# Two-layer transformer with NSA attention, differential attention and four FFNs

A Trainium2 kernel in raw Bass, and a series of changes to it. Each change is traced through the code, then its result is given.

The kernel runs nine stages over 256 tokens, held as two tiles of 128. SP loads weights into four slots, Activation and DVE split fp32 values into a high and a low part, and the tensor engine multiplies the parts into PSUM. PSUM is four banks of `acc`, two of `trb` for transposes and two of `aux`. In differential attention each job goes through `scores` on the tensor engine, `maxima` on DVE, `exps` on Activation, `join_maps` on DVE, then a transpose and `diff_values` on the tensor engine. The engines run their own streams, and counting semaphores such as `score_full`, `exp_done` and `maps_joined` order them.

## The inputs

The reference program's inputs, by name, type and shape:

~~~text
x: float32 [1, 256, 1024]
ffn1_w_gate: float32 [2, 1024, 2816]
ffn1_w_up: float32 [2, 1024, 2816]
ffn1_w_down: float32 [2, 2816, 1024]
ffn2_w_gate: float32 [2, 1024, 2816]
ffn2_w_up: float32 [2, 1024, 2816]
ffn2_w_down: float32 [2, 2816, 1024]
ln_g: float32 [2, 3, 1024]
ln_b: float32 [2, 3, 1024]
a_w_in: float32 [1, 1024, 1840]
a_cmp_pos_k: float32 [1, 32, 64]
a_cmp_w1_k: float32 [1, 2048, 128]
a_cmp_b1_k: float32 [1, 128]
a_cmp_w2_k: float32 [1, 128, 64]
a_cmp_pos_v: float32 [1, 32, 64]
a_cmp_w1_v: float32 [1, 2048, 128]
a_cmp_b1_v: float32 [1, 128]
a_cmp_w2_v: float32 [1, 128, 64]
a_w_out: float32 [1, 1024, 1024]
b_w_kv_shared: float32 [1024, 2048]
b_w_q: float32 [1, 1024, 1024]
b_lambda_q1: float32 [1, 64]
b_lambda_k1: float32 [1, 64]
b_lambda_q2: float32 [1, 64]
b_lambda_k2: float32 [1, 64]
b_subln_g: float32 [1, 128]
b_w_out: float32 [1, 1024, 1024]
~~~

## The kernel

This version passes the check below. Parts that the changes do not touch are left out, as marked.

~~~python
from contextlib import ExitStack
import concourse.bass as bass
from concourse import mybir
F32 = mybir.dt.float32
F32R = mybir.dt.float32r
BF16 = mybir.dt.bfloat16
ALU = mybir.AluOpType
ACT = mybir.ActivationFunctionType
AX = mybir.AxisListType
P = 128
SEQ, D, FF, DEPTH = 256, 1024, 2816, 2
TOKS = SEQ // P
KT = D // P
FT = FF // P
NSA_HEADS, NSA_GROUPS, DH = 16, 2, 64
CMP_BLOCK, CMP_STRIDE, HID = 32, 16, 128
N_CMP = (SEQ - CMP_BLOCK) // CMP_STRIDE + 1
SLC_BLOCK, SLC_TOPK, WINDOW = 64, 16, 512
DIFF_HEADS, DIFF_V = 8, 128
ROT = DH // 4
KV_COLS = 6 * NSA_GROUPS * DH + 3 * NSA_HEADS
ALPHA = (2 * DEPTH) ** 0.25
EPS = 1e-5
NEG = -1e30
LAMBDA_INIT = 0.8 - 0.6 * 0.7408182206817179
assert SEQ // SLC_BLOCK <= SLC_TOPK and SEQ <= WINDOW
assert TOKS == 2 and KT == 8
C_COS, C_SIN, C_CMP, C_ANY, C_HEAD, C_COLS = 0, 32, 64, 96, 98, 106
KC, VC, KS, VS, KW, VW, GT = 0, 128, 256, 384, 512, 640, 768
SLOTS = 4
UNIT = 2048
G_FULL = FF // 512
HALF = FF - 512 * G_FULL
UNITS_GU = 4 * G_FULL + 2
UNITS_DOWN = FT // 2
UNITS_FFN = UNITS_GU + UNITS_DOWN
DOWN_GROUPS = [[0, 1, 2], [3, 4, 5, 6], [7, 8, 9, 10]]
assert HALF == 256 and DOWN_GROUPS[-1][-1] == UNITS_DOWN - 1
STAGES = ["ffn0", "nsa_in", "nsa_out", "ffn1", "kv", "ffn2", "diff_q", "diff_out", "ffn3"]
STAGE_UNITS = {"nsa_in": 8, "nsa_out": 4, "kv": 8, "diff_q": 4, "diff_out": 4}
STAGE_UNITS.update({f"ffn{i}": UNITS_FFN for i in range(4)})
NORM_OF = {"ffn0": 0, "nsa_out": 1, "ffn1": 2, "ffn2": 3, "diff_out": 4, "ffn3": 5}
# ... lines 43 to 52 left out
NSA_JOBS, NSA_TURNS = attention_jobs(NSA_HEADS // 2)
DIFF_JOBS, DIFF_TURNS = attention_jobs(DIFF_HEADS // 2)
TILE0_DONE = {"nsa": (14, 15), "diff": (7, 9)}
DIFF_NORM_STEP = {0: 6, 1: 8, 2: 12}
DIFF_OUT_STEPS = {10: (0,), 11: (1,), 12: (2, 3), 13: (4,)}
LATE_PARTS = {"nsa": {6: (0,), 9: (1,), 11: (2,), 13: (3,)}, "diff": {2: (0,), 3: (2,), 4: (1,), 5: (3,)}}
def job_steps(jobs):
    for i in range(len(jobs) + 3):
        yield i, i < len(jobs), 0 <= i - 2 < len(jobs), i - 3
def ends_turn(jobs, j, turn):
    return j >= 0 and jobs[j][3] and jobs[j][0] == turn
def jobs_through(jobs, turn):
    return sum(job[0] <= turn for job in jobs)
# ... lines 66 to 78 left out
    def pair(*name):
        turn.extend([(*name, 0), (*name, 1)])
    def four(*name):
        turn.extend([(*name, part) for part in range(4)])
# ... lines 83 to 123 left out
UNIT_OF, FILL_OF, TURN_OF, SPLIT_OF = count_events()
def units_through(stage, g):
    if stage.startswith("ffn"):
        in_stage = min(4 * (g + 1), UNITS_GU) if g <= G_FULL else UNITS_FFN
    else:
        in_stage = 4 * (g + 1)
    return UNIT_OF[stage] + in_stage
TILE0_FILLS = {(s, g): e // TOKS + 1 for (s, g, tok), e in FILL_OF.items() if tok == 0}
N_UNITS = UNIT_OF["ffn3"] + UNITS_FFN
# ... lines 133 to 142 left out
def build_program(nc, x_in, const, squares_in, w_gates, w_ups, w_downs, ln_g, ln_b, w_in, w_out_a,
                  cmp_pos, cmp_w1, cmp_b1, cmp_w2, w_kv, w_q, lambdas, subln_g, w_out_b, out):
    with ExitStack() as ctx:
        def sb(name, shape, dt=F32, scope=ctx):
            return scope.enter_context(nc.sbuf_tensor(name, shape, dt))
        def sem(name):
            return ctx.enter_context(nc.semaphore(name))
# ... lines 150 to 215 left out
        def flat(t):
            return t[:].rearrange("p a b -> p (a b)")
# ... lines 218 to 225 left out
        acc = ctx.enter_context(nc.psum_tensor("acc", [P, 4, 512], F32))
        trb = ctx.enter_context(nc.psum_tensor("trb", [P, 2, 512], F32))
        aux = ctx.enter_context(nc.psum_tensor("aux", [P, 2, 512], F32))
# ... lines 229 to 286 left out
        def weights(buf, n):
            k, c = unit_shape(n)
            return buf[:, n % SLOTS, 0:k * c].rearrange("p (k c) -> p k c", k=k)
        def rows(w, r0, k, c0, c):
            return w[r0:r0 + k * P, c0:c0 + c].rearrange("(k p) c -> p k c", p=P)
        def bc(ap, *shape):
            return ap.broadcast_to(list(shape))
        def filled(eng, stage, g, tok):
            if tok == 0:
                eng.wait_ge(tile0_full, TILE0_FILLS[stage, g])
            else:
                eng.wait_ge(unit_used, units_through(stage, g))
        block = ctx.enter_context(nc.Block())
        @block.sync
        def _(sp):
            def load_x(tok):
                sp.dma_start(x[:, tok, :], x_in[tok * P:(tok + 1) * P, :]).then_inc(x_landed[tok], 16)
# ... lines 304 to 330 left out
            def load_columns(stage, w, chunks):
                n = UNIT_OF[stage]
                for c0, c in chunks:
                    for half in range(2):
                        load(n, rows(w, half * 512, 4, c0, c))
                        n += 1
            def load_rows(stage, w):
                for j in range(KT // 2):
                    load(UNIT_OF[stage] + j, rows(w, 2 * P * j, 2, 0, D))
# ... lines 340 to 347 left out
            load_ffn("ffn3")
            sp.wait_ge(x_ready, 2 * len(NORM_OF) - 1)
            sp.dma_start(out[0:P, :], x[:, 0, :]).then_inc(out_done, 16)
            for half in range(2):
# ... lines 352 to 356 left out
        def _(pool):
            step = [0]
            def link(ins):
                step[0] += 1
                ins.then_inc(pool_step, 1)
                pool.wait_ge(pool_step, step[0])
# ... lines 363 to 368 left out
            def load_norm(k):
                if k:
                    pool.wait_ge(x_ready, 2 * k)
                if k in (1, 4):
                    kind, jobs = ("nsa", NSA_JOBS) if k == 1 else ("diff", DIFF_JOBS)
                    pool.wait_ge(tr_full, TURN_OF["p", kind, len(jobs) - 1] + 1)
                for j, w in enumerate((ln_g, ln_b)):
                    pool.dma_start(norm_gb[:, j, :], w[k].partition_broadcast(P)).then_inc(norm_in, 16)
# ... lines 377 to 402 left out
            def split_units(n0, n1):
                for n in range(n0, n1):
                    split_unit(n)
            def heads_of(v, tok, c0, heads):
                return v[:, tok, c0:c0 + heads * DH].rearrange("p (h d) -> p h d", d=DH)
# ... lines 408 to 449 left out
            def diff_root(k):
                pool.wait_ge(rms_ready, k + 1)
                pool.tensor_tensor(rms[:, 2, k, :], rms[:, 1, k, :], half_pow[:], ALU.pow).then_inc(rms_pow, 1)
# ... lines 453 to 466 left out
        def _(act):
# ... lines 468 to 473 left out
            def split_units(n0, n1):
                for n in range(n0, min(n1, N_UNITS)):
                    split_unit(n, n % SLOTS, 16 * (n // SLOTS + 1), n - SLOTS + 1 if n >= SLOTS else None)
            def high_part(name, dst):
                act.wait_ge(tr_full, TURN_OF[name] + 1)
                act.activation(dst, trb[:, TURN_OF[name] % 2].rearrange("p (k c) -> p k c", c=P), ACT.Copy).then_inc(
                    tr_hi, 1)
            def copy_turned(name, dst):
                t = TURN_OF[name]
                act.wait_ge(tr_full, t + 1)
                act.activation(dst, trb[:, t % 2].rearrange("p (k c) -> p k c", c=P), ACT.Copy).then_inc(
                    tr_free[t % 2], 1)
            def copy_heads(name, tok, part, dst):
                copy_turned((*name, tok, part), dst[:, 4 * part:4 * part + 4, tok * P:(tok + 1) * P])
            def split_beside(k):
                act.wait_ge(rope_done, k + 1)
                dst, src = beside[k][:, :, 0, :], rotated[k]
                if len(src.shape) == 4:
                    for m in range(2):
                        ins = act.activation(dst[:, 2 * m:2 * m + 2], src[:, m], ACT.Copy)
                else:
                    ins = act.activation(dst, src, ACT.Copy)
                ins.then_inc(beside_hi, 1)
            def x_high(of, tok, parts=range(2)):
                for part in parts:
                    high_part(("x", of, tok, part), xt_hi[:, 4 * part:4 * part + 4, tok * P:(tok + 1) * P])
            def ffn_stage(stage, pending):
                n0, e0, t0 = UNIT_OF[stage], FILL_OF[stage, 0, 0], TURN_OF["h", stage, 0, 0]
                pending()
                def silu(tok, c):
                    act.activation(sil[:, tok, 0:c], acc[:, 2 * tok, 0:c], ACT.Silu).then_inc(silu_done, 1)
                def h_high(t, bank, g, tok, k):
                    act.wait_ge(tr_full, t + 1)
                    act.activation(ht_hi[:, bass.ds(4 * g, k), tok * P:(tok + 1) * P],
                                   trb[:, bank, 0:k * P].rearrange("p (k c) -> p k c", c=P),
                                   ACT.Copy).then_inc(tr_hi, 1)
                with act.Fori(0, G_FULL - 1) as g:
# ... lines 511 to 515 left out
                            act.wait_ge(unit_used, 4 * g + (n0 + 4))
                            silu(1, 512)
                        split_unit(n, n % SLOTS, g * 16 + 16 * (n // SLOTS + 1), g * 4 + (n - SLOTS + 1))
                    h_high(2 * g + t0, t0 % 2, g, 0, 4)
                    h_high(2 * g + (t0 + 1), (t0 + 1) % 2, g, 1, 4)
                for g in (G_FULL - 1, G_FULL):
                    c = 512 if g < G_FULL else HALF
                    filled(act, stage, g, 0)
                    silu(0, c)
                    n = n0 + 4 * (g + 1)
                    split_units(n, n + c // 128 - 1)
                    if g == G_FULL:
                        h_high(t0 + 2 * g, t0 % 2, g, 0, c // P)
                    filled(act, stage, g, 1)
                    silu(1, c)
                    split_units(n + c // 128 - 1, n + c // 128)
                    for tok in range(TOKS):
                        if tok or g < G_FULL:
                            h_high(t0 + 2 * g + tok, (t0 + tok) % 2, g, tok, c // P)
                split_units(n0 + UNITS_GU + 4, n0 + UNITS_FFN + 2)
                if stage != "ffn3":
                    x_high(stage, 0)
                split_units(n0 + UNITS_FFN + 2, n0 + UNITS_FFN + 4)
            def exps(kind, jobs, i, base):
                _, tok, heads, _ = jobs[i]
                width = P * (tok + 1)
                bank = diff_bank[i] if kind == "diff" else score_bank[i % 3]
                act.wait_ge(max_ready, base + i + 1)
                if i >= 3:
                    act.wait_ge(tr_full, TURN_OF["p", kind, i - 3] + 1)
                k = 0
                for h in heads:
                    for m in range(2):
                        ins = act.activation(probs[:, i % 3, k * width:(k + 1) * width],
                                             bank[:, k * width:(k + 1) * width], ACT.Exp,
                                             bias=neg_max[:, i % 3, k:k + 1],
                                             accum_out=sums[:, tok, m, h:h + 1])
                        k += 1
                ins.then_inc(exp_done, 1)
            def copy_p(kind, j):
                copy_turned(("p", kind, j), turned_probs[:, j % 2].rearrange("p (k c) -> p k c", c=P))
            def copy_joined(j):
                t = TURN_OF["p", "diff", j]
                act.wait_ge(tr_full, t + 1)
                act.activation(turned_probs[:, j % 2, 0:2 * P], trb[:, t % 2, 0:2 * P], ACT.Copy).then_inc(
                    tr_free[t % 2], 1)
            def squares_of(turn):
                act.wait_ge(turn_full, len(NSA_TURNS) + turn + 1)
                for k in range(4):
                    ins = act.activation(branch[0][:, k * DIFF_V:(k + 1) * DIFF_V],
                                         acc[:, 2 + turn % 2, k * DIFF_V:(k + 1) * DIFF_V], ACT.Square,
                                         accum_out=rms[:, 0, turn, k:k + 1])
                ins.then_inc(squares_summed, 1)
            def split_parts(n, parts):
                slot, (k, c) = n % SLOTS, unit_shape(n)
                act.wait_ge(raw_in[slot], 16 * (n // SLOTS + 1))
                act.wait_ge(unit_used, n - SLOTS + 1)
                for q in parts:
                    part = slice(q * k * c // 4, (q + 1) * k * c // 4)
                    ins = act.activation(w_hi[:, slot, part], raw[:, slot, part], ACT.Copy)
                if q == 3:
                    ins.then_inc(hi_ready, 1)
            split_units(0, 1)
            x_high("start", 0)
            split_units(1, 4)
            ffn_stage("ffn0", lambda: x_high("start", 1))
            n0 = UNIT_OF["nsa_in"]
            x_high("ffn0", 1)
# ... lines 584 to 597 left out
            for tok in range(TOKS):
                ins = act.activation(gate[:, tok, :], kv_a[:, tok, GT:GT + 48], ACT.Exp, scale=-1.0)
            ins.then_inc(gate_exp, 1)
            for part in range(4):
                copy_heads(("qr", "nsa"), 0, part, nqs)
            def compressed_exp(tok):
                act.wait_ge(cs_shifted, tok + 1)
                act.activation(cs[:, tok], cs[:, tok], ACT.Exp).then_inc(cexp_done, 1)
            compressed_exp(0)
            for i, sc, tr, pv in job_steps(NSA_JOBS):
                if tr:
                    copy_p("nsa", i - 2)
                for part in LATE_PARTS["nsa"].get(i, ()):
                    copy_heads(("qr", "nsa"), 1, part, nqs)
                if sc:
                    exps("nsa", NSA_JOBS, i, 0)
                if i == 1:
                    compressed_exp(1)
# ... lines 616 to 633 left out
            act.wait_ge(lam_sum, 1)
            act.activation(lam[:, 0:2], lam[:, 0:2], ACT.Exp).then_inc(lam_exp, 1)
            split_units(n0 + 4, n0 + 5)
            for part in (0, 2):
# ... lines 638 to 648 left out
            for i, sc, tr, pv in job_steps(DIFF_JOBS):
                if sc:
                    exps("diff", DIFF_JOBS, i, len(NSA_JOBS))
                if tr:
                    copy_joined(i - 2)
                if i > 3:
                    for part in LATE_PARTS["diff"].get(i, ()):
                        copy_heads(("qr", "diff"), 1, part, dqs)
                if pv >= 0 and DIFF_JOBS[pv][3]:
                    squares_of(DIFF_JOBS[pv][0])
                if i in TILE0_DONE["diff"]:
# ... lines 660 to 667 left out
        def _(dve):
            step = [0]
            def link(ins):
                step[0] += 1
                ins.then_inc(dve_step, 1)
                dve.wait_ge(dve_step, step[0])
            def split_unit(n, slot, ready):
                dve.wait_ge(hi_ready, ready)
                k, c = unit_shape(n)
                dve.tensor_tensor(w_lo[:, slot, 0:k * c], raw[:, slot, 0:k * c],
                                  w_hi[:, slot, 0:k * c].bitcast(F32), ALU.subtract).then_inc(lo_ready, 1)
            def split_units(n0, n1):
                for n in range(n0, min(n1, N_UNITS)):
                    split_unit(n, n % SLOTS, n + 1)
            def low_part(name, hi, lo):
                t = TURN_OF[name]
                dve.wait_ge(tr_hi, SPLIT_OF[name] + 1)
                dve.tensor_tensor(lo, trb[:, t % 2].rearrange("p (k c) -> p k c", c=P), hi.bitcast(F32),
                                  ALU.subtract).then_inc(tr_free[t % 2], 1)
            def x_low(of, tok, parts=range(2)):
                for part in parts:
                    at = slice(4 * part, 4 * part + 4), slice(tok * P, (tok + 1) * P)
                    low_part(("x", of, tok, part), xt_hi[:, at[0], at[1]], xt_lo[:, at[0], at[1]])
            def split_beside(k):
                dve.wait_ge(beside_hi, k + 1)
                hi, lo, src = beside[k][:, :, 0, :], beside[k][:, :, 1, :], rotated[k]
                if len(src.shape) == 4:
                    for m in range(2):
                        ins = dve.tensor_tensor(lo[:, 2 * m:2 * m + 2], src[:, m],
                                                hi[:, 2 * m:2 * m + 2].bitcast(F32), ALU.subtract)
                else:
                    ins = dve.tensor_tensor(lo, src, hi.bitcast(F32), ALU.subtract)
                ins.then_inc(beside_ready, 1)
            def copy_turned(name, dst, k=4):
                t = TURN_OF[name]
                dve.wait_ge(tr_full, t + 1)
                dve.tensor_copy(dst, trb[:, t % 2].rearrange("p (k c) -> p k c", k=k)).then_inc(tr_free[t % 2], 1)
            def norm(stage, tok):
                k = NORM_OF[stage]
                group = G_FULL + 1 if stage.startswith("ffn") else 0
                e = FILL_OF[stage, group, tok]
                filled(dve, stage, group, tok)
# ... lines 710 to 724 left out
            def ffn_stage(stage, pending):
# ... lines 726 to 729 left out
                def gated(i, tok, c):
                    dve.wait_ge(silu_done, i + 1)
                    dve.scalar_tensor_tensor(h_nat[:, tok, 0:c], sil[:, tok, 0:c], 0.5, acc[:, 2 * tok + 1, 0:c],
                                             ALU.mult, ALU.mult).then_inc(acc_free, 1)
                def h_low(s, bank, g, tok, k):
                    dve.wait_ge(tr_hi, s + 1)
                    dve.tensor_tensor(ht_lo[:, bass.ds(4 * g, k), tok * P:(tok + 1) * P],
                                      trb[:, bank, 0:k * P].rearrange("p (k c) -> p k c", c=P),
                                      ht_hi[:, bass.ds(4 * g, k), tok * P:(tok + 1) * P].bitcast(F32),
                                      ALU.subtract).then_inc(tr_free[bank], 1)
                with dve.Fori(0, G_FULL - 1) as g:
                    gated(2 * g + i0, 0, 512)
# ... lines 742 to 795 left out
            def out_stage(stage):
# ... lines 797 to 802 left out
                split_units(n + 3, n + 4)
            def maxima(jobs, i, base, bank):
                _, tok, heads, _ = jobs[i]
                maps = 2 * len(heads)
# ... lines 807 to 846 left out
            def queries_out(tok):
                filled(dve, "nsa_in", 1, tok)
                dve.tensor_scalar(nq[:, tok, :], acc[:, 2 * tok:2 * tok + 2].rearrange("p a c -> p (a c)"),
                                  DH ** -0.5, None, ALU.mult).then_inc(acc_free, 1)
            def copy_queries(tok):
                for part in range(2):
                    copy_turned(("q", tok, part), nqt[:, 4 * part:4 * part + 4, tok * P:(tok + 1) * P])
# ... lines 854 to 892 left out
            def nsa_mix(turn):
                tok, g = NSA_TURNS[turn]
                h0 = g * 8
                heads = slice(h0, h0 + 8)
                dve.wait_ge(exp_done, jobs_through(NSA_JOBS, turn))
                link(dve.reciprocal(share[:, :, 0:8], sums[:, tok, :, heads]))
                link(dve.tensor_tensor(share[:, :, 0:8], share[:, :, 0:8],
# ... lines 900 to 903 left out
                parts = [(aux[:, 1], csum[:, tok, heads]), (acc[:, 2], share[:, 0, 0:8]), (acc[:, 3], share[:, 1, 0:8])]
                for j, (to, (bank, f)) in enumerate(zip(dst, parts)):
                    if j == 0:
                        dve.wait_ge(cmp_out, turn + 1)
                    if j == 1:
                        dve.wait_ge(turn_full, turn + 1)
                    ins = dve.tensor_tensor(to, bank.rearrange("p (h d) -> p h d", d=DH),
                                            bc(f.unsqueeze(2), P, 8, DH), ALU.mult)
                ins.then_inc(turn_read, 1)
# ... lines 913 to 915 left out
            compressed_shift(0)
            for i, sc, tr, pv in job_steps(NSA_JOBS):
                if sc:
                    maxima(NSA_JOBS, i, 0, score_bank[i % 3])
                if i == 0:
                    copy_queries(1)
# ... lines 922 to 926 left out
                if i in (4, 5):
                    compressed_share(i - 4)
                if pv >= 0 and NSA_JOBS[pv][3]:
                    nsa_mix(NSA_JOBS[pv][0])
                if i in TILE0_DONE["nsa"]:
                    x_low("nsa_o", 0, [TILE0_DONE["nsa"].index(i)])
# ... lines 933 to 954 left out
            def diff_queries_out(tok):
                filled(dve, "diff_q", 0, tok)
                dve.wait_ge(beside_ready, 5 + tok)
                dve.tensor_scalar(dq[:, tok, :], acc[:, 2 * tok:2 * tok + 2].rearrange("p a c -> p (a c)"),
                                  DH ** -0.5, None, ALU.mult).then_inc(acc_free, 1)
# ... lines 960 to 964 left out
            def copy_heads(name, tok, part, dst):
                copy_turned((name, "diff", tok, part), dst[:, 4 * part:4 * part + 4, tok * P:(tok + 1) * P])
# ... lines 967 to 969 left out
                for q in parts:
                    part = slice(q * k * c // 4, (q + 1) * k * c // 4)
                    ins = dve.tensor_tensor(w_lo[:, slot, part], raw[:, slot, part], w_hi[:, slot, part].bitcast(F32),
                                            ALU.subtract)
                if q == 3:
                    ins.then_inc(lo_ready, 1)
            split_parts(n0 + 4, (0, 1))
            copy_heads("kr", 0, 1, dks[:, 0])
            split_parts(n0 + 4, (2, 3))
            copy_heads("kr", 0, 3, dks[:, 0])
            split_beside(6)
            copy_heads("kr", 1, 1, dks[:, 0])
            copy_heads("kr", 1, 3, dks[:, 0])
            split_parts(n0 + 5, (0,))
            copy_heads("ks", 0, 1, dks[:, 1])
            split_parts(n0 + 5, (1,))
            copy_heads("ks", 0, 3, dks[:, 1])
            copy_heads("ks", 1, 1, dks[:, 1])
            copy_heads("ks", 1, 3, dks[:, 1])
            diff_queries_out(1)
            for part in (1, 3):
                copy_heads("qr", 0, part, dqs)
            split_parts(n0 + 5, (2, 3))
            def join_maps(i):
                _, tok, heads, _ = DIFF_JOBS[i]
                width = P * (tok + 1)
                hs = slice(heads[0], heads[-1] + 1)
                dve.wait_ge(exp_done, len(NSA_JOBS) + i + 1)
                link(dve.reciprocal(share[:, 1, hs], sums[:, tok, 1, hs]))
                link(dve.scalar_tensor_tensor(share[:, 0, hs], sums[:, tok, 0, hs], lam[:, 3:4], share[:, 1, hs],
                                              ALU.mult, ALU.mult))
                for k, h in enumerate(heads):
                    first = probs[:, i % 3, 2 * k * width:(2 * k + 1) * width]
                    second = probs[:, i % 3][:, (2 * k + 1) * width:(2 * k + 2) * width]
                    ins = dve.scalar_tensor_tensor(first, second, share[:, 0, h:h + 1], first, ALU.mult, ALU.add)
                ins.then_inc(maps_joined, 1)
            def diff_sums(turn):
                tok, g = DIFF_TURNS[turn]
                first_sums = sums[:, tok, 0, 4 * g:4 * g + 4]
                link(dve.scalar_tensor_tensor(rms[:, 1, turn, :], first_sums, EPS, first_sums, ALU.mult, ALU.mult))
                dve.wait_ge(squares_summed, turn + 1)
                dve.scalar_tensor_tensor(rms[:, 1, turn, :], rms[:, 0, turn, :], 1.0 / DIFF_V, rms[:, 1, turn, :],
                                         ALU.mult, ALU.add).then_inc(rms_ready, 1)
            def diff_norm(turn):
                tok, g = DIFF_TURNS[turn]
                o, to = acc[:, 2 + turn % 2], dq[:, tok, g * 512:(g + 1) * 512]
                dve.wait_ge(rms_pow, turn + 1)
                for k in range(4):
                    at = slice(k * DIFF_V, (k + 1) * DIFF_V)
                    ins = dve.scalar_tensor_tensor(to[:, at], o[:, at], rms[:, 2, turn, k:k + 1], sub_g[:], ALU.mult,
                                                   ALU.mult)
                ins.then_inc(turn_mixed, 1)
            for i, sc, tr, pv in job_steps(DIFF_JOBS):
                if sc:
                    maxima(DIFF_JOBS, i, len(NSA_JOBS), diff_bank[i])
                if i == 0:
                    split_beside(7)
                if i and i - 1 < len(DIFF_JOBS):
                    join_maps(i - 1)
                if i <= 3:
                    for part in LATE_PARTS["diff"].get(i, ()):
                        copy_heads("qr", 1, part, dqs)
                for turn in range(len(DIFF_TURNS) - 1):
                    if i == DIFF_NORM_STEP[turn]:
                        diff_norm(turn)
                if pv >= 0 and DIFF_JOBS[pv][3]:
                    diff_sums(DIFF_JOBS[pv][0])
                if i in TILE0_DONE["diff"]:
                    x_low("diff_o", 0, [TILE0_DONE["diff"].index(i)])
            diff_norm(len(DIFF_TURNS) - 1)
            x_low("diff_o", 1)
            out_stage("diff_out")
            ffn_stage("ffn3", lambda: x_low("diff_out", 1))
        @block.tensor
        def _(pe):
            def three(out_ap, s_hi, s_lo, hi, lo, first, last):
                pe.matmul(out_ap, s_hi, hi, start=first, stop=False)
                pe.matmul(out_ap, s_hi, lo, start=False, stop=False)
                return pe.matmul(out_ap, s_lo, hi, start=False, stop=last)
            def columns_unit(n, j, tok, inner=None):
                hi, lo = weights(w_hi, n), weights(w_lo, n)
                cols = hi.shape[2]
                for k in range(4):
                    if inner and k in inner:
                        inner[k]()
                    kt = 4 * (j % 2) + k
# ... lines 1056 to 1077 left out
            def run_units(tok, n0, js, emit, ready=None, between=None, inner=None):
                for pos, j in enumerate(js):
                    n = n0 + j
                    if between and pos in between:
                        between[pos]()
                    if tok == 0:
                        pe.wait_ge(lo_ready, n + 1 if ready is None else ready + pos)
                    ins = emit(n, j, tok, inner[pos]) if inner and pos in inner else emit(n, j, tok)
                    if tok == 1:
                        ins.then_inc(unit_used, 1)
                return ins
            def turn_blocks(t, bank, blocks, wait):
                if wait is not None:
                    pe.wait_ge(tr_free[bank], wait)
                for j, b in enumerate(blocks):
                    ins = pe.transpose(trb[:, bank, j * P:(j + 1) * P], b, ident)
                ins.then_inc(tr_full, 1)
            def turn(name, blocks):
                t = TURN_OF[name]
                turn_blocks(t, t % 2, blocks, t // 2 if t >= 2 else None)
            def turn_wide(name, src, parts=range(2)):
                for part in parts:
                    turn((*name, part), [src[:, (4 * part + j) * P:(4 * part + j + 1) * P] for j in range(4)])
            def turn_x(stage, tok):
                pe.wait_ge(x_ready, 2 * NORM_OF[stage] + tok + 1)
                turn_wide(("x", stage, tok), x[:, tok, :])
            def copied(*name):
                t = TURN_OF[name]
                pe.wait_ge(tr_free[t % 2], t // 2 + 1)
            def open_acc(e):
                if e >= 2:
                    pe.wait_ge(acc_free, e - 1)
            def finish(tok, ins):
                if tok == 0:
                    ins.then_inc(tile0_full, 1)
# ... lines 1113 to 1118 left out
            def ffn_stage(stage, turn_rest, operand, next_x):
                n0, e0, t0 = UNIT_OF[stage], FILL_OF[stage, 0, 0], TURN_OF["h", stage, 0, 0]
                def turn_h(g, tok, k):
                    pe.wait_ge(acc_free, 2 * g + (e0 + tok + 1))
                    turn_blocks(None, (t0 + tok) % 2, [h_nat[:, tok, j * P:(j + 1) * P] for j in range(k)],
                                g + (t0 + tok) // 2)
# ... lines 1125 to 1147 left out
                for i, js in enumerate(DOWN_GROUPS):
                    if i == len(DOWN_GROUPS) - 1:
                        for tok in range(TOKS):
                            copied("h", stage, G_FULL, tok)
                    ins = run_units(0, n0 + UNITS_GU, js, emit, between={
                        len(js) - 1: lambda: turn_h(G_FULL, 1, 2)}
                        if i == 0 else None)
                    if i == len(DOWN_GROUPS) - 1:
                        finish(0, ins)
                    if i == 0:
                        open_acc(e + 1)
                    if stage == "ffn3" and i == len(DOWN_GROUPS) - 1:
                        for half in range(2):
                            for j in js:
# ... lines 1162 to 1167 left out
                    ins = run_units(1, n0 + UNITS_GU, js, emit, between={
                        3: lambda: turn_x(stage, 0)} if next_x and i == len(DOWN_GROUPS) - 1 else None)
                    if i == len(DOWN_GROUPS) - 1:
                        finish(1, ins)
            def nsa_out_stage():
                n0, e = UNIT_OF["nsa_out"], FILL_OF["nsa_out", 0, 0]
                emit = rows_unit(xt_hi, xt_lo, KT)
                def turn_o():
                    pe.wait_ge(turn_mixed, len(NSA_TURNS))
                    turn_wide(("x", "nsa_o", 1), nq[:, 1, :])
                pe.wait_ge(exp_done, len(NSA_JOBS))
                group(0, e, n0, range(4), emit, {3: turn_o}, ("x", "nsa_o", 0))
                group(1, e + 1, n0, range(4), emit, {3: lambda: turn_x("nsa_out", 0)}, ("x", "nsa_o", 1))
            def scores(jobs, i, bank, q_t, key_t):
                _, tok, heads, _ = jobs[i]
                width = P * (tok + 1)
                k = 0
                for h in heads:
                    for m in range(2):
                        for part in range(2):
                            pe.matmul(bank[:, k * width:(k + 1) * width], q_t(h, m)[:, tok * P:(tok + 1) * P],
                                      key_t(h, m, part)[:, 0:width], start=(part == 0), stop=False)
                        ins = pe.matmul(bank[:, (k + 1) * width - P:(k + 1) * width], id_bf[:], diag_bf[:],
                                        start=False, stop=True)
                        k += 1
                ins.then_inc(score_full, 1)
            def turn_p(kind, i, base):
                pe.wait_ge(exp_done, base + i + 1)
                turn(("p", kind, i), [probs[:, i % 3, j * P:(j + 1) * P] for j in range(4)])
            def values(kind, jobs, j, v_of, width, first, per_turn):
                turn_no, tok, heads, last = jobs[j]
                if j == 0 or jobs[j - 1][3]:
                    first(turn_no)
                copied("p", kind, j)
                k = 0
                for h in heads:
                    for m in range(2):
                        for kb in range(tok + 1):
                            ins = pe.matmul(acc[:, 2 + m, (h % per_turn) * width:(h % per_turn + 1) * width],
                                            turned_probs[:, j % 2, k * P:(k + 1) * P], v_of(h, m, kb), start=(kb == 0),
                                            stop=(kb == tok))
# ... lines 1209 to 1211 left out
            def warm_up(n):
                for _ in range(n):
                    pe.matmul(aux[:, 0, 0:P], id_bf[:], id_bf[:], start=True, stop=True)
# ... lines 1215 to 1219 left out
            def turn_start():
                pe.wait_ge(x_landed[1], 16)
                turn_wide(("x", "start", 1), x[:, 1, :])
            ffn_stage("ffn0", turn_start, ("x", "start"), True)
            n0 = UNIT_OF["nsa_in"]
            def turn_kc(b):
                pe.wait_ge(k_dup, 2)
                turn(("kc", b), [y[:, tok, b * 256 + g * P:b * 256 + (g + 1) * P] for g in range(NSA_GROUPS)
                                 for tok in range(TOKS)])
            def turn_kr(m):
                pe.wait_ge(beside_ready, 2)
                turn(("kr", m), [beside[tok][:, 2 * m + g].rearrange("p s d -> p (s d)").bitcast(F32)
                                 for g in range(NSA_GROUPS) for tok in range(TOKS)])
            def swap_halves(name, of, src):
                t = TURN_OF[name]
                copied(*of)
                pe.wait_ge(tr_free[t % 2], t // 2)
                pe.matmul(trb[:, t % 2], swap, src, start=True, stop=True).then_inc(tr_full, 1)
            def hidden(b):
                copied("kc", b)
                pe.wait_ge(w1_in, 32)
                w = w1k if b == 0 else w1v[:]
                for pair in range(CMP_BLOCK // 2):
                    ins = pe.matmul(aux[:, b, 0:2 * N_CMP], w[:, pair, :], blk[:, b, pair, :], start=(pair == 0),
# ... lines 1244 to 1254 left out
            def turn_q(tok):
                pe.wait_ge(acc_free, FILL_OF["nsa_in", 1, tok] + 1)
                turn_wide(("q", tok), nq[:, tok, :])
            def turn_heads(name, tok, part, k):
                pe.wait_ge(beside_ready, k + 1)
                turn((*name, tok, part), [beside[k][:, 4 * part + j].rearrange("p s d -> p (s d)").bitcast(F32)
                                          for j in range(4)])
# ... lines 1262 to 1282 left out
            def nsa_first(turn_no):
                tok, g = NSA_TURNS[turn_no]
                if turn_no:
                    pe.wait_ge(turn_read, turn_no)
                else:
                    pe.wait_ge(cs_copied, 2)
                    copied("pc")
# ... lines 1290 to 1292 left out
            pe.wait_ge(acc_free, e + 3)
            for i, sc, tr, pv in job_steps(NSA_JOBS):
                if i < 8 and i % 2 == 0:
                    copied("qr", "nsa", 0, i // 2)
                if 8 <= i < 24 and i % 4 == 0:
                    copied("qr", "nsa", 1, i // 4 - 2)
                if i == 0:
# ... lines 1300 to 1303 left out
                if sc:
                    if i >= 3:
                        pe.wait_ge(exp_done, i - 2)
                    scores(NSA_JOBS, i, score_bank[i % 3], lambda h, m: nqs[:, h], lambda h, m, part: nks[:, part, m, h // 8])
                if i == 0:
                    turn_q(1)
# ... lines 1310 to 1319 left out
                if pv >= 0:
                    values("nsa", NSA_JOBS, pv,
                           lambda h, m, kb: kv_a[:, kb, (VS, VW)[m] + (h // 8) * DH:(VS, VW)[m] + (h // 8 + 1) * DH],
                           DH, nsa_first, 8)
# ... lines 1324 to 1336 left out
            def swap_keys(parts):
                for tok, part in parts:
                    swap_halves(("ks", "diff", tok, part), ("kr", "diff", tok, part),
                                dks[:, 0, 4 * part:4 * part + 4, tok * P:(tok + 1) * P])
            parts = [(tok, part) for tok in range(TOKS) for part in range(4)]
            group(0, e, n0, range(4), columns_unit,
                  {3: lambda: turn_x("ffn2", 1)}, ("x", "ffn2", 0))
            group(1, e + 1, n0, range(4), columns_unit, None, ("x", "ffn2", 1), inner={
                1: {k: lambda k=k: turn_heads(("kr", "diff"), 0, k, 4) for k in range(4)},
                2: {k: lambda k=k: turn_heads(("kr", "diff"), 1, k, 5) for k in range(4)},
                3: {k: lambda k=k: swap_keys(parts[2 * k:2 * k + 2]) for k in range(4)}})
            for part in range(4):
                turn_heads(("qr", "diff"), 0, part, 6)
            def diff_values(j):
                turn_no, tok, heads, last = DIFF_JOBS[j]
                if j == 0:
                    pe.wait_ge(acc_free, e + 1)
                elif DIFF_JOBS[j - 1][3] and turn_no >= 2:
                    pe.wait_ge(turn_mixed, len(NSA_TURNS) + turn_no - 1)
                copied("p", "diff", j)
                k = 0
                for h in heads:
                    for kb in range(tok + 1):
                        ins = pe.matmul(acc[:, 2 + turn_no % 2, (h % 4) * DIFF_V:(h % 4 + 1) * DIFF_V],
                                        turned_probs[:, j % 2, k * P:(k + 1) * P],
                                        v_b[:, kb, h * DIFF_V:(h + 1) * DIFF_V], start=(kb == 0), stop=(kb == tok))
                        k += 1
                if last:
                    ins.then_inc(turn_full, 1)
            def diff_out_piece(kt):
                n = UNIT_OF["diff_out"] + kt // 2
                if kt == 0:
                    pe.wait_ge(exp_done, len(NSA_JOBS) + 8)
                if kt % 4 == 0:
                    copied("x", "diff_o", 0, kt // 4)
                pe.wait_ge(lo_ready, n + 1)
                for c in range(2):
                    cols = slice(c * 512, (c + 1) * 512)
                    ins = three(acc[:, c], xt_hi[:, kt, 0:P], xt_lo[:, kt, 0:P], weights(w_hi, n)[:, kt % 2, cols],
                                weights(w_lo, n)[:, kt % 2, cols], kt == 0, kt == KT - 1)
                if kt == KT - 1:
                    finish(0, ins)
            for i, sc, tr, pv in job_steps(DIFF_JOBS):
                if i in (0, 2):
                    for m in range(2):
                        copied("qr", "diff", 0, 2 * m + i // 2)
                if i in (4, 8):
                    for m in range(2):
                        copied("qr", "diff", 1, 2 * m + i // 8)
                if i == 0:
                    pe.wait_ge(acc_free, e)
                    for tok, part in parts:
                        copied("ks", "diff", tok, part)
                if sc:
                    if i >= 3:
                        pe.wait_ge(exp_done, len(NSA_JOBS) + i - 1 - (i < 10))
                    scores(DIFF_JOBS, i, diff_bank[i], lambda h, m: dqs[:, 8 * m + h],
                           lambda h, m, part: dks[:, part, 8 * m + h])
                for kt in DIFF_OUT_STEPS.get(i, ()):
                    diff_out_piece(kt)
                if tr:
                    pe.wait_ge(maps_joined, i - 1)
                    _, tok, heads, _ = DIFF_JOBS[i - 2]
                    turn(("p", "diff", i - 2), [probs[:, (i - 2) % 3, j * P:(j + 1) * P]
                                                for j in ((0, 1) if tok else (0, 2))])
                for part in LATE_PARTS["diff"].get(i, ()):
                    turn_heads(("qr", "diff"), 1, part, 7)
                if pv >= 0:
                    diff_values(pv)
                if i in TILE0_DONE["diff"]:
                    half = TILE0_DONE["diff"].index(i)
                    pe.wait_ge(turn_mixed, len(NSA_TURNS) + half + 1)
                    turn_wide(("x", "diff_o", 0), dq[:, 0, :], [half])
            for kt in (5, 6):
                diff_out_piece(kt)
            pe.wait_ge(turn_mixed, len(NSA_TURNS) + len(DIFF_TURNS))
            turn_wide(("x", "diff_o", 1), dq[:, 1, :])
            diff_out_piece(7)
            group(1, FILL_OF["diff_out", 0, 1], UNIT_OF["diff_out"], range(4), rows_unit(xt_hi, xt_lo, KT),
                  {3: lambda: turn_x("diff_out", 0)}, ("x", "diff_o", 1))
            ffn_stage("ffn3", lambda: turn_x("diff_out", 1), ("x", "diff_out"), False)
def constants():
    import numpy as np
    c = np.zeros((P, C_COLS), np.float32)
    q = np.arange(P)
    squares = np.concatenate([np.eye(P), np.where(q[None, :] <= q[:, None], 0.0, NEG)], 1).astype(np.float32)
    half = ROT // 2
    inv = np.float32(500000.0) ** (-np.arange(half, dtype=np.float32) * np.float32(2.0) / np.float32(ROT))
    ang = np.arange(SEQ, dtype=np.float32)[:, None] * inv[None, :].astype(np.float32)
    for tok in range(TOKS):
        a = np.tile(ang[tok * P:(tok + 1) * P], (1, 2))
# ... lines 1428 to 1435 left out
def kernel(**inputs):
# ... lines 1437 to 1441 left out
    def dram(name, a):
        a = np.ascontiguousarray(a)
        arrays[name] = a
        return nc.dram_tensor(name, a.shape, mybir.dt.from_np(a.dtype), kind="ExternalInput").ap()
    a = {k: np.asarray(v) for k, v in inputs.items()}
    def ffn(which):
        return [dram(f"ffn{b}_{which}_{layer}", a[f"ffn{b}_{which}"][layer]) for layer in range(DEPTH) for b in (1, 2)]
    def two(name):
        return [a[f"a_cmp_{name}_k"][0], a[f"a_cmp_{name}_v"][0]]
    args = [
# ... lines 1452 to 1468 left out
        nc.dram_tensor("out", (SEQ, D), F32, kind="ExternalOutput").ap(),
# ... lines 1470 to 1474 left out
~~~

## The check

Each version is built for the chip and then run in the instruction-level simulator with its race detector on. The run must end, and the outputs must be finite and agree with the reference within bounds. A version can fail by a data race (a PSUM bank conflict among them), a semaphore race, a deadlock, NaN or inf, wrong values, a read of memory that it has not written, or a refusal by the build. The simulator fills memory that was never written with NaN and refuses most reads of bytes that still belong to an earlier tile.

## Change 1, to the kernel above

~~~diff
--- before.py
+++ after.py
@@ -546,8 +546,9 @@
                 k = 0
                 for h in heads:
                     for m in range(2):
-                        ins = act.activation(probs[:, i % 3, k * width:(k + 1) * width],
-                                             bank[:, k * width:(k + 1) * width], ACT.Exp,
+                        s = bank[:, k * width:(k + 1) * width]
+                        p = s if kind == "diff" and m else probs[:, i % 3, k * width:(k + 1) * width]
+                        ins = act.activation(p, s, ACT.Exp,
                                              bias=neg_max[:, i % 3, k:k + 1],
                                              accum_out=sums[:, tok, m, h:h + 1])
                         k += 1
@@ -1000,7 +1001,7 @@
                                               ALU.mult, ALU.mult))
                 for k, h in enumerate(heads):
                     first = probs[:, i % 3, 2 * k * width:(2 * k + 1) * width]
-                    second = probs[:, i % 3][:, (2 * k + 1) * width:(2 * k + 2) * width]
+                    second = diff_bank[i][:, (2 * k + 1) * width:(2 * k + 2) * width]
                     ins = dve.scalar_tensor_tensor(first, second, share[:, 0, h:h + 1], first, ALU.mult, ALU.add)
                 ins.then_inc(maps_joined, 1)
             def diff_sums(turn):
@@ -1389,7 +1390,7 @@
                         copied("ks", "diff", tok, part)
                 if sc:
                     if i >= 3:
-                        pe.wait_ge(exp_done, len(NSA_JOBS) + i - 1 - (i < 10))
+                        pe.wait_ge(maps_joined, i - 1 - (i < 10))
                     scores(DIFF_JOBS, i, diff_bank[i], lambda h, m: dqs[:, 8 * m + h],
                            lambda h, m, part: dks[:, part, 8 * m + h])
                 for kt in DIFF_OUT_STEPS.get(i, ()):
~~~

The change has `exps` write the diff second maps in place in the score bank, `join_maps` read them there, and `scores` wait on `maps_joined`. Two things are to be checked: whether the count in `scores`' wait covers the `join_maps` read of the bank's previous job, and whether `diff_out_piece` writes `acc[:, 0:2]` only after every `join_maps` read of those banks.

`join_maps` increments `maps_joined` once per job, on its last read. The new wait asks for `i - 2` joins below step 10 and `i - 1` from there, so jobs 0 to `i - 3`, then 0 to `i - 2`. The replaced line named the same jobs through `exp_done`, so the bank's previous job is among them. `join_maps` itself waits for its job's `exp_done`, so the in-place writes are finished too. The count is reachable: `join_maps(i - 2)` runs at DVE step `i - 1`, behind `maxima(i - 1)`, and needs no score of job `i`.

The first `diff_out_piece` is issued at step 10, after `scores(10)`, whose wait is 10 - 1 = 9 joins, jobs 0 to 8. The kernel wrote `acc[:, 0:2]` there knowing only the exponentials through job 8, so later jobs lie elsewhere and every reader is covered.

The operands are legal by the Trainium skill's page "PSUM — Partial Sum Buffer": Activation writes fp32, and DVE takes one tensor from PSUM.

Verdict: it passes the check.

Result: the version passed the check.

## Change 2, on top of change 1

This one passes the check and is taken as given; a later change starts from it.

~~~diff
--- before.py
+++ after.py
@@ -1368,6 +1368,7 @@
                 n = UNIT_OF["diff_out"] + kt // 2
                 if kt == 0:
                     pe.wait_ge(exp_done, len(NSA_JOBS) + 8)
+                    pe.wait_ge(maps_joined, 8)
                 if kt % 4 == 0:
                     copied("x", "diff_o", 0, kt // 4)
                 pe.wait_ge(lo_ready, n + 1)
~~~

## Change 3, on top of change 2

~~~diff
--- before.py
+++ after.py
@@ -1001,7 +1001,7 @@
                                               ALU.mult, ALU.mult))
                 for k, h in enumerate(heads):
                     first = probs[:, i % 3, 2 * k * width:(2 * k + 1) * width]
-                    second = diff_bank[i][:, (2 * k + 1) * width:(2 * k + 2) * width]
+                    second = probs[:, i % 3][:, (2 * k + 1) * width:(2 * k + 2) * width]
                     ins = dve.scalar_tensor_tensor(first, second, share[:, 0, h:h + 1], first, ALU.mult, ALU.add)
                 ins.then_inc(maps_joined, 1)
             def diff_sums(turn):
~~~

The change points `join_maps`' `second` operand back at `probs`, while `exps` still writes the diff second maps into the score bank. Two things are to be checked: whether the second-map columns of `probs[:, i % 3]` hold job `i`'s exponentials when `join_maps` reads them, and whether the `maps_joined` waits still order `exps`' bank writes before the bank's next matmuls.

In the version it starts from, `exps` picks `p = s if kind == "diff" and m else probs[:, i % 3, k * width:(k + 1) * width]`. For a diff job only the first maps go to `probs`; each second map's exponentials stay in `diff_bank[i]`. `join_maps` now reads columns `(2 * k + 1) * width` onward of `probs[:, i % 3]`, which job `i` has not written. Those bytes are old: the NSA jobs filled all four 128-column blocks of each slot, as `turn_p` reads them, so memory has been written, and whatever stands there now belongs to other work.

`sums` still receives the true sums through `accum_out`, so `share` is a correct factor applied to foreign numbers. `first` becomes the first map plus a scaled unrelated block, for every head of both token tiles. The transpose and `diff_values` carry that to the output.

The ordering holds: `maps_joined` at `n` implies `join_maps(n - 1)`, which waited for `exp_done` of that job, so the bank writes have ended before the next matmuls. The failure is in the values alone.

Verdict: it gives wrong values.

Result: the version gave wrong values.

~~~text
output 0 (1, 256, 1024): relative error 9.713e-01 (under 2e-2 is asked for); farthest at (0, 6, 790): -3.663541793823242 for 1.5512629747390747
~~~

## Change 4, on top of change 1

~~~diff
--- before.py
+++ after.py
@@ -1390,7 +1390,7 @@
                         copied("ks", "diff", tok, part)
                 if sc:
                     if i >= 3:
-                        pe.wait_ge(maps_joined, i - 1 - (i < 10))
+                        pe.wait_ge(exp_done, len(NSA_JOBS) + i - 1 - (i < 10))
                     scores(DIFF_JOBS, i, diff_bank[i], lambda h, m: dqs[:, 8 * m + h],
                            lambda h, m, part: dks[:, part, 8 * m + h])
                 for kt in DIFF_OUT_STEPS.get(i, ()):
~~~

The change returns the wait before the diff `scores` from `maps_joined` to `exp_done`, with second maps still kept in the score bank. Two things are to be checked: whether the `exp_done` count implies that `join_maps` has finished reading the bank that `scores` overwrites, and whether the `exp_done` wait in `diff_out_piece` implies the same for `acc[:, 0:2]`.

`scores(10)` waits for `exp_done` at `len(NSA_JOBS)` + 10 - 1, nine exponentials, through job 8. From step 10 `acc[:, 0:2]` takes the output pieces, `acc[:, 2:4]` the values and `trb` the transposes, so scores alternate between the two `aux` banks and job 10 takes job 8's. `join_maps(8)` waits for the same `len(NSA_JOBS)` + 9, so one increment releases both engines.

DVE then still has two linked operations on `share` before it reads `second` from that bank. The tensor engine's last wait on joins, at step 9, was `maps_joined` at 8, jobs 0 to 7. Its matmuls for job 10 can overwrite the bank before or during the read, and nothing orders the two. By the Trainium skill's page "PSUM — Partial Sum Buffer" such an overlap is a bank collision on the chip too.

In `diff_out_piece` the `exp_done` count of 8 does not itself cover the joins of jobs 6 and 7, but the step 9 wait for eight joins precedes it and covers jobs 0 to 7, so `acc[:, 0:2]` is safe. The race is on `aux`.

Verdict: it fails with a data race.

Result: the version failed with a data race.

~~~text
PsumBankConflict: PSUM bank conflict (core 0): DVE READ(aux) and the earlier PE WRITE(aux) both use PSUM bank 6, partitions 0-31, and nothing orders them: the earlier instruction is PE instruction #4059 and engine DVE is only synchronized with PE instructions through #4045. Two engines may not access one 2048-byte PSUM bank within the same 32-partition quadrant at the same time, reads included and whether or not their bytes overlap (here partitions 0-127 on PE and 0-127 on DVE): the bank is one single-ported RAM per partition and the hardware does not arbitrate. On trn2 the NEFF runs to completion and NRT reports TRAINIUM_NC_ERROR_TYPE_PSUM_COLLISION (NRT_EXEC_COMPLETED_WITH_ERR, code 1004), a colliding read can return corrupted data and a colliding Activation or DVE write is mostly dropped; measured for every pairing of a PE write, an Activation read or write and a DVE read or write in one block, clean across quadrants and across banks. Order the two with a semaphore wait, or put them on different banks. (neuron-cc's scheduler fences such pairs, in a pass concourse does not run; Tile serializes the accesses to each PSUM bank.)
[cut]
~~~
